# A change to a kernel

A Trainium2 kernel in raw Bass. Each change is traced through the code before it is run; then its result is given, and at the end why.

## The inputs

From the reference program:

~~~python
D_MODEL = 1024
BATCH = 1
SEQ = 512
DEPTH = 2
GRID_W = 64
CTX_LEN = 256
HEAD_DIM = 64
N_GROUPS = 4
GROUP_WIDTH = D_MODEL // N_GROUPS
MIX_WIDTH = N_GROUPS * GROUP_WIDTH
N_HEADS = GROUP_WIDTH // HEAD_DIM
N_KV_HEADS = N_HEADS // 2
KV_WIDTH = N_KV_HEADS * HEAD_DIM
WIN = 128
BLOCK = 128
NA_ROWS = 8
NA_COLS = 16
HGRN_CHUNK = 64
D_FF = 256 * ((8 * D_MODEL // 3 + 255) // 256)
CONV_W = 3
ROPE_BASE = 10000.0
ALPHA = (2 * DEPTH) ** 0.25
BETA = (8 * DEPTH) ** -0.25
EPS = 1e-6
IN_SPLIT = (GROUP_WIDTH, KV_WIDTH, KV_WIDTH,
            GROUP_WIDTH, KV_WIDTH, KV_WIDTH,
            GROUP_WIDTH, GROUP_WIDTH, GROUP_WIDTH, GROUP_WIDTH, GROUP_WIDTH,
            GROUP_WIDTH, GROUP_WIDTH, GROUP_WIDTH)
IN_WIDTH = sum(IN_SPLIT)
kernel_name = 'hybrid_parallel_groups_dit_block'
_drawn_inputs = setup_inputs
def setup_inputs(seed: int = 0) -> dict:
    key = jax.random.key(seed)
    ks = jax.random.split(key, 19)
    f32 = jnp.float32
    nrm = lambda k, shape, s: jax.random.normal(k, shape, f32) * s
    return {
        'x': nrm(ks[0], (BATCH, SEQ, D_MODEL), 1.0),
        'c': nrm(ks[1], (BATCH, D_MODEL), 1.0),
        'ctx': nrm(ks[2], (BATCH, CTX_LEN, D_MODEL), 1.0),
        'c_ctx': nrm(ks[3], (D_MODEL,), 1.0),
        'w_mod': nrm(ks[4], (DEPTH, D_MODEL, 6 * D_MODEL), 0.5 * D_MODEL ** -0.5),
        'b_mod': nrm(ks[5], (DEPTH, 6 * D_MODEL), 0.02),
        'w_in': nrm(ks[6], (DEPTH, D_MODEL, IN_WIDTH), D_MODEL ** -0.5),
        'w_out': nrm(ks[7], (DEPTH, MIX_WIDTH, D_MODEL), BETA * MIX_WIDTH ** -0.5),
        'ln_g': 1.0 + nrm(ks[8], (DEPTH, 2, D_MODEL), 0.02),
        'ln_b': nrm(ks[9], (DEPTH, 2, D_MODEL), 0.02),
        'attn_sink': nrm(ks[10], (DEPTH, N_HEADS), 1.0),
        'qk_norm': 1.0 + nrm(ks[11], (DEPTH, 2, HEAD_DIM), 0.02),
        'hgrn_lb_logits': nrm(ks[12], (2, DEPTH, GROUP_WIDTH), 1.0),
        'hgrn_onorm': 1.0 + nrm(ks[13], (DEPTH, GROUP_WIDTH), 0.02),
        'na_rpb': nrm(ks[14], (DEPTH, N_HEADS, 2 * NA_ROWS - 1, 2 * NA_COLS - 1), 0.1),
        'ffn_w_up': nrm(ks[15], (DEPTH, D_MODEL, 2 * D_FF), D_MODEL ** -0.5),
        'ffn_conv_w': nrm(ks[16], (DEPTH, CONV_W, 2 * D_FF), CONV_W ** -0.5),
        'ffn_conv_b': nrm(ks[17], (DEPTH, 2 * D_FF), 0.02),
        'ffn_w_down': nrm(ks[18], (DEPTH, D_FF, D_MODEL), BETA * D_FF ** -0.5),
    }
def setup_inputs(seed=0):
    import zlib
    import numpy as np
    out = dict(_drawn_inputs(seed))
    spreads = {}
    factors = {'ctx': 6.257,
     'c_ctx': 2.754,
     'b_mod': 5.721,
     'attn_sink': 64.0,
     'qk_norm': 8.0,
     'hgrn_lb_logits': 8.0,
     'hgrn_onorm': 47.695,
     'na_rpb': 64.0,
     'ffn_conv_b': 8.0}
    for name, (base, spread) in spreads.items():
        noise = np.random.default_rng([zlib.crc32(name.encode()), seed]).standard_normal(out[name].shape)
        drawn = base * np.exp(spread * noise) if base else spread * noise
        out[name] = jnp.asarray(drawn.astype(out[name].dtype))
    for name, factor in factors.items():
        out[name] = (out[name] * factor).astype(out[name].dtype)
    return out
~~~

## The kernel

This version passes the check below. Parts that the changes do not touch are left out, as marked.

~~~python
import concourse.bass as bass
from concourse import mybir
from contextlib import ExitStack
import math
D_MODEL, SEQ, CTX, DEPTH = 1024, 512, 256, 2
P = 128
KT = D_MODEL // P
TOK = SEQ + CTX
NLT, NCT = SEQ // P, CTX // P
NT = NLT + NCT
HEADS, HD = 4, 64
D_FF = 256 * ((8 * D_MODEL // 3 + 255) // 256)
FT = D_FF // P
ALPHA = (2 * DEPTH) ** 0.25
EPS = 1e-6
SCALE = HD ** -0.5
NEG = -1e30
LEVELS = 7
GRID_W, NA_ROWS, NA_COLS = 64, 8, 16
BIAS_ROWS = 2 * NA_ROWS - 2
SLOT = 2048
RING = 3
ACT_LEVELS = 2
KDN = 4
DN_GROUPS = -(-FT // KDN)
QA, KVA, QB, KVB, QC, IC, FCF, FCB, GC, QD, KD, VD = range(12)
IN_ORDER = (QC, GC, IC, FCF, FCB, QA, KVA, QB, KVB, QD, KD, VD)
FEATURE = (QC, FCF, FCB, QD, KD)
LATENT_ONLY = (QA, QB, QC, GC, QD)
OWN_SLOTS = 9
MOD_FIRST = 8
# ... lines 32 to 42 left out
        nxt = list(range(24)) if l + 1 < DEPTH else []
# ... lines 44 to 51 left out
STREAM = weight_stream()
SLOT_AT = {key: n for n, key in enumerate(STREAM)}
def ring_plan():
    last, count, plan, place = {}, [0] * RING, [], 0
    for n, (kind, l, _, _) in enumerate(STREAM):
        place = (place + 1) % RING
        if place == 0 and (kind in ("up", "down") or (kind == "mod" and l > 0)):
            place = 1
        count[place] += 1
        plan.append((place, count[place], last.get(place)))
        last[place] = n
    return plan
PLAN = ring_plan()
ENTRY = 2 * TOK + 2 * 512
def hybrid_backbone(nc, weights, x, ctx_in, consts, masks, params, bias_d, ln_rows, out):
    f32, u8 = mybir.dt.float32, mybir.dt.uint8
    f32r = mybir.dt.float32r
    ALU, ACT, AX = mybir.AluOpType, mybir.ActivationFunctionType, mybir.AxisListType.X
    stack = ExitStack()
    starts = {}
    def sb(name, cols, dt=f32):
        starts[name] = nc.sbuf_base
        return stack.enter_context(nc.sbuf_tensor(name, [P, cols], dt))
    def sem(name):
        return stack.enter_context(nc.semaphore(name))
    with stack:
        H = sb("H", NT * D_MODEL)
        X = sb("X", KT * TOK)
        U = sb("U", 21504)
        W = sb("W", 9984)
        WR = sb("WR", RING * SLOT)
        CN = sb("CN", 1024)
        MK = sb("MK", 2 * LEVELS * 64, u8)
        PR = sb("PR", 1312)
        MOD = sb("MOD", DEPTH * 96)
        SC = sb("SC", 104)
        ST = sb("ST", 4 * 32 + 64 + 64)
        PS = [stack.enter_context(nc.psum_tensor(f"PS{i}", [P, 1024], f32)) for i in range(4)]
        XH = nc.alloc_sbuf_tensor_at("XH", [P, KT * TOK], f32r, offset=starts["X"])
        XL = nc.alloc_sbuf_tensor_at("XL", [P, KT * TOK], f32r, offset=starts["U"] + 4 * FT * TOK)
        EU = nc.alloc_sbuf_tensor_at("EU", [P, 8 * ENTRY], f32r, offset=starts["U"])
        EW = nc.alloc_sbuf_tensor_at("EW", [P, 2 * ENTRY], f32r, offset=starts["W"] + 4 * 6656)
        WS = nc.alloc_sbuf_tensor_at("WS", [P, 2 * SLOT], f32r, offset=starts["W"] + 4 * 7680)
        def bank(n, cols=512):
            return PS[n // 2][:, (n % 2) * 512:(n % 2) * 512 + cols]
# ... lines 97 to 103 left out
        def uview(at, blocks, cols):
            return U[:, at:at + blocks * cols].rearrange("p (b c) -> p b c", b=blocks)
        cq, ci = uview(0, 2, TOK), uview(1536, NT, 256)
# ... lines 107 to 112 left out
        g3 = uview(0, FT, TOK)
        ident = CN[:, 0:128]
        cosv = CN[:, 128:384].rearrange("p (t d) -> p t d", t=NLT)
        sinv = CN[:, 384:640].rearrange("p (t d) -> p t d", t=NLT)
        amask = CN[:, 640:1024]
        mk4 = MK[:, :].rearrange("p (d m t) -> p d m t", d=2, m=LEVELS)
        cvec = PR[:, 0:16]
        bmod = PR[:, 16:112].rearrange("p (l j) -> p l j", l=DEPTH)
# ... lines 121 to 132 left out
        mhalf = SC[:, 64:64 + 32]
        mod3 = MOD[:, :].rearrange("p (l j v) -> p l j v", l=DEPTH, j=48)
        ring = WR[:, :].rearrange("p (r c) -> p r c", r=RING)
        raw = W[:, 0:1536].rearrange("p (r c) -> p r c", r=3)
        rot = W[:, 1536:3072].rearrange("p (r c) -> p r c", r=3)
        ra = W[:, 3072:3584]
        rb = W[:, 3584:4096]
        rss = W[:, 4096:4112]
        maccs = [W[:, a:a + 1024].rearrange("p (r v c) -> p r v c", r=2, v=2) for a in (5120, 6144)]
        macc_of = lambda mac: maccs[mac > 24 - MOD_FIRST][:, mac % 2]
        EX = [W[:, i * 1152:(i + 1) * 1152].rearrange("p (e t) -> p e t", e=9) for i in range(2)]
        QE = [W[:, 2304 + i * 1024:2304 + (i + 1) * 1024] for i in range(2)]
        QL = [q[:, P:].rearrange("p (m h t) -> p m h t", m=LEVELS, h=2) for q in QE]
        KE = [W[:, 4352 + i * 1024:4352 + (i + 1) * 1024].rearrange("p (e t) -> p e t", e=8) for i in range(2)]
        YB = [W[:, 6400 + i * 256:6400 + (i + 1) * 256] for i in range(2)]
        QK = [W[:, 6912 + i * 128:6912 + (i + 1) * 128] for i in range(2)]
        KB = [W[:, 7424 + i * 128:7424 + (i + 1) * 128] for i in range(4)]
        CB = [W[:, 7936 + i * 128:7936 + (i + 1) * 128] for i in range(2)]
        AT = [[W[:, 8192 + (2 * d + i) * 256:8192 + (2 * d + i + 1) * 256].rearrange("p (h t) -> p h t", h=2)
               for i in range(2)] for d in range(2)]
        SS = W[:, 9216:9728].rearrange("p (d b v) -> p d b v", d=2, b=2)
        KDT = [W[:, 9728 + i * 128:9728 + (i + 1) * 128] for i in range(2)]
        osq = W[:, 0:1536]
        PB = [W[:, i * 768:(i + 1) * 768] for i in range(3)]
        PT = [W[:, 2304 + i * 768:2304 + (i + 1) * 768] for i in range(2)]
        OB = [W[:, 3840 + i * 256:3840 + (i + 1) * 256] for i in range(2)]
# ... lines 159 to 166 left out
        DEC = ST[:, 216:220]
# ... lines 168 to 179 left out
        dve_step = sem("dve_step")
# ... lines 181 to 208 left out
        qe = sem("qe")
        ke = sem("ke")
        maps = sem("maps")
        kdt = sem("kdt")
        kd_in = sem("kd_in")
        atd = sem("atd")
        o_sum = sem("o_sum")
        kv_sum = sem("kv_sum")
# ... lines 217 to 247 left out
        def has_ctx(l):
            return l + 1 < DEPTH
        def tiles(l):
            return NT if has_ctx(l) else NLT
# ... lines 252 to 354 left out
        LAG = 2
# ... lines 356 to 424 left out
        def ga_before(m):
            return sum(4 if has_ctx(l) else 2 for l, _ in res[:m])
        def ro_parts(n):
            return sum(4 if has_ctx(l) else 2 for l in range(n))
        def flat_end(l):
            return [o for o in flat if o.a.l <= l][-1].done
# ... lines 431 to 462 left out
        def split_parts(q, nt):
            e = q.entry
            return (e[:, 0:nt * P], e[:, TOK:TOK + nt * P]), (e[:, 2 * TOK:2 * TOK + 512], e[:, 2 * TOK + 512:])
        def rows_of(q):
            return ring[:, PLAN[SLOT_AT[q.key]][0], (q.k % KDN) * 512:(q.k % KDN) * 512 + 512]
        def before_up(l):
            n = max(n for n in range(SLOT_AT["up", l, 0, 0]) if PLAN[n][0] == 0)
            return release[STREAM[n]]
        def wait_all(eng, *pairs):
            for s, v in pairs:
                if v > 0:
                    eng.wait_ge(s, v)
        def att_end(l):
            return len([a for a in atts if a.l <= l])
        def unit_end(l):
            us = [u for u in units if u.l <= l]
            return len(us), sum(u.out for u in us), sum(u.state for u in us)
        def mods_done(l):
            return 24 * (l + 1)
        def half_slot(u):
            return ring[:, PLAN[SLOT_AT[u.key]][0], :].rearrange("p (k h c) -> p k h c", k=KT, h=2)[:, :, u.half, :]
        def turned(u):
            return PS[1 + u.g % 2][:, LEVELS * P:(LEVELS + 1) * P]
        block = stack.enter_context(nc.Block())
        @block.sync
        def _(sp):
            for dst, src in ((PR[:, 0:1248], params), (CN[:, :], consts), (W[:, 0:2 * LEVELS * 64], masks)):
                sp.dma_start(dst, src).then_inc(consts_in, 16)
            sp.dma_start(h3[:, 0:NLT, :], x.rearrange("(t p) d -> p t d", p=P)).then_inc(h_in, 16)
            sp.dma_start(h3[:, NLT:NT, :], ctx_in.rearrange("(t p) d -> p t d", p=P)).then_inc(h_in, 16)
            for n, key in enumerate(STREAM):
                place, count, before = PLAN[n]
                if before is not None:
                    sp.wait_ge(*release[STREAM[before]])
                if place == 0 and key[1] > 0 and STREAM[before][1] < key[1]:
                    sp.wait_ge(acc_sum, 2 * tiles_before[2 * key[1]])
                half = key[0] == "down" and key[3] == DN_GROUPS - 1 and FT % KDN
                cols = (FT % KDN) * 512 if half else SLOT
                sp.dma_start(ring[:, place, 0:cols], weights[n, :, 0:cols]).then_inc(w_arrived[place], 16)
        @block.tensor
        def _(pe):
            def slot(key):
                place, count, _ = PLAN[SLOT_AT[key]]
                pe.wait_ge(w_arrived[place], 16 * count)
                return ring[:, place, :]
            def mod_products(wk, b):
                for jj in range(2):
                    for k in range(KT):
                        mm = pe.matmul(bank(b)[:, 2 * jj:2 * jj + 2], wk[:, k, jj * P:(jj + 1) * P], scv[:, k, :],
                                       start=(k == 0), stop=(k == KT - 1))
                mm.then_inc(mod_sum, 1)
            def mod_sums(mac, out4):
                pe.wait_ge(mac_done, mac)
                for jj in range(2):
                    for v in range(2):
                        mm = pe.matmul(out4[:, 2 * jj + v:2 * jj + v + 1], macc_of(mac)[:, v, jj * P:(jj + 1) * P], ones,
                                       start=True, stop=True)
                mm.then_inc(mod_sum, 1)
# ... lines 521 to 555 left out
            def projections(l, js):
                for j in js:
# ... lines 558 to 578 left out
                    for q in j.turns:
# ... lines 580 to 584 left out
                        if q.slot in (QA, QB):
                            for g in range(2):
                                for i in range(2):
                                    mm = pe.transpose(tb[:, g * 256 + i * P:g * 256 + (i + 1) * P],
                                                      r3[:, i, g * P:(g + 1) * P], ident)
                        else:
                            for i in range(2):
                                mm = pe.transpose(tb[:, i * P:(i + 1) * P], r3[:, i, 0:P], ident)
                        mm.then_inc(rot_tp, 1)
            def hgrn(l):
                us = units_of[l]
                wait_all(pe, (mod_done, own_of[l][-1].after[1]), (qk_in, max(j.r for j in jobs_of[l] if j.rope) + 1))
                def score_maps(u):
                    par = u.g % 2
                    pe.wait_ge(qe, u.no + 1)
                    pe.wait_ge(zeroed, l + 1)
                    for m in range(LEVELS):
                        mm = pe.matmul(PS[1 + par][:, m * P:(m + 1) * P], KE[par][:, m, :],
                                       QL[par][:, m, :, :].rearrange("p h t -> p (h t)"), start=True, stop=True)
                    mm.then_inc(maps, 1)
                def turn_keys(u):
                    pe.transpose(turned(u), KE[u.g % 2][:, 7, :], ident).then_inc(kdt, 1)
                def outputs(u):
                    vslice = ci[:, u.t, u.b * P:(u.b + 1) * P]
                    if u.out:
                        ob = bank(7)
                        pe.wait_ge(atd, u.no + 1)
                        if u.no >= 1:
                            pe.wait_ge(o_out, u.no)
                        if u.step >= 1:
                            prev = [w for w in us if w.d == u.d and w.b == u.b and w.step == u.step - 1][0]
                            pe.wait_ge(s_new, prev.ns + 1)
                        pe.matmul(ob[:, P:P + 2], QK[u.g % 2], sel, start=True, stop=True)
                        for hh in range(2):
                            oh = ob[:, hh * 64:(hh + 1) * 64]
                            pe.matmul(oh, QE[u.g % 2][:, 0:P], SS[:, u.d, u.b, hh * 64:(hh + 1) * 64],
                                      start=True, stop=False)
                            mm = pe.matmul(oh, AT[u.d][u.no % 2][:, hh, :], vslice[:, hh * 64:(hh + 1) * 64],
                                           start=False, stop=True)
                        mm.then_inc(o_sum, 1)
                    if u.state:
                        pe.wait_ge(kd_in, u.ns + 1)
                        if u.ns >= 1:
                            pe.wait_ge(s_new, u.ns)
                        pe.matmul(bank(6)[:, 0:P], KDT[u.ns % 2], vslice, start=True, stop=True).then_inc(kv_sum, 1)
                for i in range(len(us) + 1):
                    if i < len(us):
                        u = us[i]
                        pe.wait_ge(ke, u.g + 1)
                        if i >= 2:
                            if us[i - 2].out:
                                pe.wait_ge(atd, us[i - 2].no + 1)
                            if us[i - 2].state:
                                pe.wait_ge(kd_in, us[i - 2].ns + 1)
                        if u.out:
                            score_maps(u)
# ... lines 641 to 656 left out
            def attention(l):
# ... lines 658 to 661 left out
                def scores(a):
# ... lines 663 to 671 left out
                    if a.hi > a.lo:
                        pe.matmul(sbk[:, 0:(a.hi - a.lo) * P], q, kk[:, a.lo * P:a.hi * P], start=True, stop=True)
                    pe.matmul(sbk[:, 512:512 + CTX], q, kk[:, SEQ:TOK], start=True, stop=True).then_inc(sc_sum, 1)
                def turn(o):
                    if o.prev:
# ... lines 677 to 688 left out
                def values(a):
                    if a.h == 0 and a.quad - atts_of[l][0].quad >= 2:
                        pe.wait_ge(o_norm, a.quad - 1)
                    last = a.p_items[-1]
                    wait_all(pe, (pt_act, last.done[0]), (pt_dve, last.done[1]))
                    ob = bank(6 + a.quad % 2)[:, a.h * 64:(a.h + 1) * 64]
                    vc = slice(a.h * 64, a.h * 64 + 64) if a.grp == "D" else slice((a.h // 2) * 64, (a.h // 2) * 64 + 64)
                    for i, kt in enumerate(a.keys):
                        mm = pe.matmul(ob, PT[a.g % 2][:, i * P:(i + 1) * P], vv[a.grp][:, kt, vc],
                                       start=(i == 0), stop=(i == len(a.keys) - 1))
                    mm.then_inc(o_pv, 1)
# ... lines 700 to 729 left out
                def product(job, t, q):
                    acts, rows = split_parts(q, tiles(l))
                    for n, (a, b) in enumerate(((0, 0), (0, 1), (1, 0))):
                        mm = pe.matmul(bank((job + 4) % 8), acts[a][:, t * P:(t + 1) * P], rows[b],
                                       start=(q.k == 0 and n == 0), stop=(q.k == total - 1 and n == 2))
                    return mm
                def first_use(job):
                    if 4 <= job < 8:
                        pe.wait_ge(ga_in, ga_before(m + 1))
                    if job >= 8:
                        pe.wait_ge(acc_read, base + job - 8 + 1)
# ... lines 741 to 789 left out
        def _(act):
            steps = [0]
            def step(ins):
                steps[0] += 1
                ins.then_inc(act_step, 1)
                act.wait_ge(act_step, steps[0])
# ... lines 796 to 799 left out
            def modulate_latent(m):
                l, j0, _ = stages[m]
                act.wait_ge(mod_done, MOD_FIRST if m == 0 else mods_done(l))
                for k in range(KT):
                    act.wait_ge(tp_lat, KT * m + k + 1)
                    to = x3[:, k, 0:SEQ]
                    if m % 2:
                        to = xv[:, k % 2, :]
                        if k >= 2:
                            act.wait_ge(x_low, KT * (m // 2) + k - 1)
                    act.activation(to, bank(k % 2), ACT.Identity, bias=mod3[:, l, j0 + k, 0:1],
                                   scale=mod3[:, l, j0 + 8 + k, 0:1]).then_inc(x_lat, 1)
            def take_projections(l, js):
                dest = {QC: lambda a: cq[:, a, :], FCF: lambda a: cz[0][:, a, :], FCB: lambda a: cz[1][:, a, :],
                        QD: lambda a: qT["D"][:, a, :]}
                tok_dest = {IC: ci, GC: cg, VD: vv["D"]}
                for j in js:
                    if j.kind != "mod":
                        act.wait_ge(job_sum, j.sum)
                        ps3 = bank(j.bank).rearrange("p (i c) -> p i c", i=2)
                        if j.slot == KD:
                            lo, hi = (0, SEQ) if j.b == 0 else (SEQ, TOK)
                            act.wait_ge(padded, l + 1)
                            for hh in range(2):
                                rows = slice(64 * hh, 64 * hh + 64)
                                ins = act.activation(kT["D"][rows, 2 * j.a + hh, lo:hi], bank(j.bank)[rows, 0:hi - lo], ACT.Copy)
                        elif j.kind == "feat":
                            lo, hi = (0, SEQ) if j.b == 0 else (SEQ, TOK)
                            func, sc = {QC: (ACT.Silu, 1.0), FCF: (ACT.Exp, -1.0), FCB: (ACT.Exp, -1.0)}.get(
                                j.slot, (ACT.Copy, 1.0))
                            ins = act.activation(dest[j.slot](j.a)[:, lo:hi], bank(j.bank)[:, 0:hi - lo], func, scale=sc)
                        elif j.rope:
                            if j.slot in (KVA, KVB):
                                v = vv["A" if j.slot == KVA else "B"]
                                act.activation(v[:, 2 * j.a:2 * j.a + 2, :], ps3[:, :, P:], ACT.Copy)
                            if j.r >= 3:
                                act.wait_ge(roped, j.r - 2)
                            ins = act.activation(raw[:, j.r % 3, :], bank(j.bank), ACT.Copy)
                        else:
                            ins = act.activation(tok_dest[j.slot][:, 2 * j.a:2 * j.a + 2, :], ps3,
                                                 ACT.Silu if j.slot == GC else ACT.Copy)
                        ins.then_inc(job_act, 1)
                    for q in j.turns:
                        act.wait_ge(rot_tp, q.r + 1)
                        grp = "A" if q.slot in (QA, KVA) else "B"
                        tb = bank(6 + q.r % 2)
                        cols = slice(q.a * 256, q.a * 256 + 256)
                        if q.slot in (QA, QB):
                            ins = act.activation(qT[grp][:, :, cols], tb.rearrange("p (g t) -> p g t", g=2), ACT.Copy)
                        else:
                            act.wait_ge(padded, l + 1)
                            for hh in range(2):
                                rows = slice(64 * hh, 64 * hh + 64)
                                ins = act.activation(kT[grp][rows, hh, cols], tb[rows, 0:256], ACT.Copy)
                        ins.then_inc(qk_in, 1)
            def hgrn(l):
                us = units_of[l]
                act.preload_act_table_set("natural_log_exp_and_others")
                for i in range(-3, len(us)):
                    if 0 <= i + 3 < len(us):
                        u = us[i + 3]
                        act.wait_ge(yk, u.g + 1)
                        act.activation(YB[u.g % 2], YB[u.g % 2], ACT.Ln).then_inc(lnr, 1)
                    if 0 <= i + 2 < len(us):
                        u = us[i + 2]
                        last = (P - 1, 0)[u.d]
                        act.wait_ge(subs, u.g + 1)
                        if u.g >= 2:
                            act.wait_ge(ke, u.g - 1)
                        if u.g >= 2 and units[u.g - 2].out:
                            act.wait_ge(qe, units[u.g - 2].no + 1)
                        if u.ns >= 4:
                            act.wait_ge(s_new, u.ns - 3)
                        E, cb = EX[u.g % 2], CB[u.g % 2]
                        if u.out:
                            for m in range(ACT_LEVELS):
                                w = P >> m
                                for n in range(P // w):
                                    ref = n * w + w // 2 - 1 + u.d
                                    act.activation(E[:, 1 + m, n * w:(n + 1) * w], cb[:, n * w:(n + 1) * w], ACT.Abs,
                                                   bias=cb[:, ref:ref + 1], scale=-1.0)
                            step(act.activation(E[:, 1 + ACT_LEVELS:8, :], E[:, 1 + ACT_LEVELS:8, :], ACT.Abs))
                            act.activation(E[:, 0, :], cb, ACT.Exp)
                            act.activation(E[:, 1:8, :], E[:, 1:8, :], ACT.Exp, scale=-1.0)
                        act.activation(DEC[:, u.g % 4:u.g % 4 + 1], cb[:, last:last + 1], ACT.Exp)
                        act.activation(E[:, 8, :], cb, ACT.Exp, bias=cb[:, last:last + 1], scale=-1.0).then_inc(expd, 1)
                    if i >= 0 and us[i].state:
                        u = us[i]
                        act.wait_ge(kdt, u.ns + 1)
                        if u.ns >= 2:
                            act.wait_ge(kv_sum, u.ns - 1)
                        act.activation(KDT[u.ns % 2], turned(u), ACT.Copy).then_inc(kd_in, 1)
                    take_projections(l, beside.get((l, i - 1), []))
                for i in (len(us) - 1, len(us)):
                    take_projections(l, beside[l, i])
                n = 0
                for b in range(2):
                    for lo, hi in ((0, NLT), (NLT, tiles(l))):
                        if hi > lo:
                            act.wait_ge(ro_tp, ro_parts(l) + n + 1)
                            act.activation(x3[:, 4 + b, lo * P:hi * P], bank(n)[:, 0:(hi - lo) * P],
                                           ACT.Copy).then_inc(ro_in, 1)
                            n += 1
                act.dma_start(biasv, bias_d[l]).then_inc(bias_in, 16)
            def attention(l):
                au = atts_of[l]
                for i in range(len(au) + LAG + 3):
                    if i < len(au):
                        a = au[i]
                        sbk, pb = PS[a.g % 2], PB[a.g % 3]
                        nl = (a.hi - a.lo) * P
                        s4 = stat[:, a.quad % 4]
# ... lines 912 to 925 left out
                    for o in items_at[l, i]:
# ... lines 927 to 930 left out
                        if o.kind == "p":
                            if o.a.g - au[0].g >= 2:
                                act.wait_ge(o_pv, o.a.g - 1)
                            act.activation(PT[o.a.g % 2][:, o.lo * P:o.hi * P], tb[:, 0:(o.hi - o.lo) * P],
                                           ACT.Copy).then_inc(pt_act, 1)
                        else:
                            k0 = {"A": 0, "B": 2, "D": 6}[o.a.grp]
                            act.activation(x3[:, k0:k0 + 2, o.a.t * P:(o.a.t + 1) * P],
                                           tb[:, 0:256].rearrange("p (k t) -> p k t", k=2),
                                           ACT.Copy).then_inc(pt_act, 1)
            def gates(m):
                l, i = res[m]
                base = ga_before(m)
                n = 0
                for v in range(2 if has_ctx(l) else 1):
                    for hf in range(2):
                        act.wait_ge(ga_sum, base + n + 1)
                        if n == 0:
                            act.dma_start(lnp, ln_rows[2 * l + i].partition_broadcast(P)).then_inc(ln_in, 16)
                        act.activation(gav[:, v, hf * 512:(hf + 1) * 512], bank(2 * v + hf), ACT.Copy).then_inc(ga_in, 1)
                        n += 1
                src = (x3, g3)[i]
                if i == 0:
                    wait_all(act, (pt_act, flat_end(l)[0]), (ro_in, ro_parts(l + 1)))
                for q in k_tiles[m]:
# ... lines 956 to 959 left out
                    acts, rows = split_parts(q, tiles(l))
                    act.activation(acts[0], src[:, q.k, 0:tiles(l) * P], ACT.Copy).then_inc(tile_high, 1)
                    act.activation(rows[0], rows_of(q), ACT.Copy).then_inc(tile_high, 1)
            def ffn(l):
                n = TOK if has_ctx(l) else SEQ
                def gate(j):
                    jg = FT * l + j
                    act.wait_ge(conv_done, 2 * jg + 1)
                    if jg >= 2:
                        act.wait_ge(hid_ready, jg - 1)
                    act.activation(sl[jg % 2][:, 0:n], at[jg % 2][:, 0:n], ACT.Silu).then_inc(gate_ready, 1)
                act.wait_ge(*before_up(l))
                real = [u for u in ups_of[l] if u.kind == "up"]
                def high_part(u):
                    if u.half == 0:
                        act.wait_ge(w_arrived[PLAN[SLOT_AT[u.key]][0]], 16 * PLAN[SLOT_AT[u.key]][1])
                    if u.c >= 2:
                        act.wait_ge(up_sum, u.c - 1)
                    act.activation(ws5[:, u.c % 2, 0], half_slot(u), ACT.Copy).then_inc(w_high, 1)
                high_part(real[0])
                high_part(real[1])
# ... lines 981 to 1008 left out
        def _(dve):
            steps = [0]
            def mark(ins):
                steps[0] += 1
                ins.then_inc(dve_step, 1)
            def step(ins):
                mark(ins)
                dve.wait_ge(dve_step, steps[0])
# ... lines 1017 to 1054 left out
            step(dve.tensor_copy(MK[:, :], W[:, 0:2 * LEVELS * 64]))
            def mod_out(l, i, src):
                b = bmod[:, l, 2 * i:2 * i + 2].unsqueeze(2).broadcast_to([P, 2, 2])
                o = mod3[:, l, 2 * i:2 * i + 2, :]
                s3 = src[:, 0:4].rearrange("p (j v) -> p j v", j=2)
                if 4 <= i < 8 or 16 <= i < 20:
                    step(dve.tensor_tensor(o, s3, b, ALU.add))
                    dve.tensor_scalar(o, o, 1.0, None, ALU.add).then_inc(mod_done, 1)
                else:
                    dve.tensor_tensor(o, s3, b, ALU.add).then_inc(mod_done, 1)
# ... lines 1065 to 1087 left out
            def rotate(j):
# ... lines 1089 to 1135 left out
                for i in range(2):
# ... lines 1137 to 1146 left out
                    for f in range(2):
                        ins = dve.tensor_tensor(b5[:, :, :, f, :], s5[:, :, :, 1 - f, :],
                                                t5[:, :, f, :].unsqueeze(1).broadcast_to([P, heads, 2, HD // 4]), ALU.mult)
                        mark(ins)
                dve.wait_ge(dve_step, steps[0])
# ... lines 1152 to 1163 left out
                    elif j.is_e:
                        lo, hi = (0, SEQ) if j.b == 0 else (SEQ, TOK)
                        d = 0 if j.slot == FCF else 1
                        z = cz[d][:, j.a, lo:hi]
                        e = 2 * d + j.a
                        dve.wait_ge(job_act, j.after[0])
                        step(dve.tensor_scalar(z, z, 1.0, None, ALU.add))
                        step(dve.reciprocal(z, z))
                        dve.tensor_scalar(z, z, oml4[:, l, e:e + 1], lb4[:, l, e:e + 1], ALU.mult,
                                          ALU.add).then_inc(e_in, 1)
                    elif j.rope:
                        rotate(j)
            def later(a, u, w):
                return a.rearrange("p (n f t) -> p n f t", f=2, t=w)[:, :, 1 - u.d, :]
            def hgrn(l):
                us = units_of[l]
                dve.wait_ge(rot_tp, max(j.r for j in jobs_of[l] if j.rope) + 1)
                step(dve.memset(W[:, 2304:4352], 0.0))
                dve.memset(W[:, 8192:9728], 0.0).then_inc(zeroed, 1)
                dve.wait_ge(zeroed, l + 1)
                for i in range(-2, len(us) + 1):
                    if 0 <= i + 2 < len(us):
                        u = us[i + 2]
                        E, cb, ln = EX[u.g % 2], CB[u.g % 2], YB[u.g % 2]
                        dve.wait_ge(lnr, u.g + 1)
                        if u.g >= 2:
                            dve.wait_ge(expd, u.g - 1)
                            dve.wait_ge(ke, u.g - 1)
                            dve.wait_ge(subs, u.g)
                            if units[u.g - 2].out:
                                dve.wait_ge(qe, units[u.g - 2].no + 1)
                        r = slice(None, None, 1 - 2 * u.d)
                        scan = dve.tensor_tensor_scan(cb[:, r], ln[:, 0:P][:, r], ln[:, P:2 * P][:, r], 0.0,
                                                      ALU.add, ALU.add)
                        if not u.out:
                            scan.then_inc(subs, 1)
                        else:
                            step(scan)
                            for m in range(ACT_LEVELS, LEVELS):
                                half = P >> (m + 1)
                                ref = half - 1 + u.d
                                c3 = cb.rearrange("p (n w) -> p n w", w=2 * half)
                                ins = dve.tensor_tensor(E[:, 1 + m, :].rearrange("p (n w) -> p n w", w=2 * half), c3,
                                                        c3[:, :, ref:ref + 1].broadcast_to([P, P // (2 * half), 2 * half]),
                                                        ALU.subtract)
                            ins.then_inc(subs, 1)
                    nxt = us[i + 1] if 0 <= i + 1 < len(us) and us[i + 1].out else None
                    cur = us[i] if 0 <= i < len(us) and us[i].out else None
                    if nxt:
                        u = nxt
                        dve.wait_ge(expd, u.g + 1)
                        if u.no >= 2:
                            dve.wait_ge(o_sum, u.no - 1)
                        dve.tensor_tensor(QE[u.g % 2][:, 0:P], EX[u.g % 2][:, 0, :], cq[:, u.b, u.t * P:(u.t + 1) * P],
                                          ALU.mult)
                    if cur:
                        u = cur
                        if u.no >= 2:
                            dve.wait_ge(o_sum, u.no - 1)
                        dve.wait_ge(maps, u.no + 1)
                        maps4 = PS[1 + u.g % 2][:, 0:LEVELS * P].rearrange("p (m h c) -> p m h c", m=LEVELS, h=2)
                    for m in range(LEVELS):
                        w = P >> (m + 1)
                        if nxt:
                            for hh in range(2):
                                rows = slice(64 * hh, 64 * hh + 64)
                                ins = dve.tensor_tensor(
                                    QL[nxt.g % 2][rows, m, hh, :].rearrange("p (n t) -> p n t", t=w),
                                    later(EX[nxt.g % 2][rows, 1 + m, :], nxt, w),
                                    later(cq[rows, nxt.b, nxt.t * P:(nxt.t + 1) * P], nxt, w), ALU.mult)
                            if m == LEVELS - 1:
                                ins.then_inc(qe, 1)
                        if cur:
                            if m >= 1:
                                dve.wait_ge(dve_step, steps[0])
                            if (m + 1) * P > 512 >= m * P and u.state:
                                dve.wait_ge(kd_in, u.ns + 1)
                            dst = AT[u.d][u.no % 2].rearrange("p h (n f t) -> p h n f t", f=2, t=w)[:, :, :, 1 - u.d, :]
                            src = maps4[:, m, :, :].rearrange("p h (n t) -> p h n t", t=w)
                            msk = mk4[:, u.d, m, :].rearrange("p (n t) -> p n t", t=w).unsqueeze(1)
                            ins = dve.copy_predicated(dst, msk.broadcast_to([P, 2, 64 // w, w]), src)
                            if m < LEVELS - 1:
                                mark(ins)
                            else:
                                ins.then_inc(atd, 1)
                    if cur:
                        dve.wait_ge(atd, u.no + 1)
                    if i >= 1:
                        u = us[i - 1]
                        if u.out:
                            dve.wait_ge(o_sum, u.no + 1)
# ... lines 1255 to 1259 left out
                            if u.d == 1:
                                step(dve.tensor_tensor(o, base, o, ALU.add))
                                base = o
                            for hh in range(2):
                                c = slice(64 * hh, 64 * hh + 64)
                                ins = dve.scalar_tensor_tensor(o[:, c], ci[:, u.t, u.b * P + 64 * hh:u.b * P + 64 * hh + 64],
                                                               ob[:, P + hh:P + hh + 1], base[:, c], ALU.mult, ALU.add)
                            ins.then_inc(o_out, 1)
                        if u.state:
                            dve.wait_ge(kv_sum, u.ns + 1)
                            if u.ns >= 1:
                                dve.wait_ge(s_new, u.ns)
                            for hh in range(2):
                                rows, cols = slice(64 * hh, 64 * hh + 64), slice(64 * hh, 64 * hh + 64)
                                s = SS[rows, u.d, u.b, cols]
                                ins = dve.scalar_tensor_tensor(s, s, DEC[rows, u.g % 4:u.g % 4 + 1], bank(6)[rows, cols],
                                                               ALU.mult, ALU.add)
# ... lines 1277 to 1367 left out
                def normalise(t):
                    b = bnb[:, (tb + t) % 3, :]
                    dve.wait_ge(rstd_ready, tb + t + 1)
                    step(dve.scalar_tensor_tensor(h3[:, t, :], h3[:, t, :], b[:, 12:13], lnp[:, 0:1024], ALU.subtract,
                                                  ALU.mult))
                    dve.scalar_tensor_tensor(h3[:, t, :], h3[:, t, :], b[:, 14:15], lnp[:, 1024:2048], ALU.mult,
                                             ALU.add).then_inc(ln_done, 1)
                def low_parts(qs):
                    for q in qs:
                        dve.wait_ge(tile_high, 2 * q.q + 1)
                        high, low = split_parts(q, nt)[0]
                        dve.tensor_tensor(low, (x3, g3)[i][:, q.k, 0:nt * P], high, ALU.subtract).then_inc(acts_low, 1)
# ... lines 1380 to 1444 left out
        def _(pool):
            steps = [0]
            def step(ins):
                steps[0] += 1
                ins.then_inc(pool_step, 1)
                pool.wait_ge(pool_step, steps[0])
            roots = [0]
            pool.wait_ge(halves, 1)
            def head_roots(l):
                for j in jobs_of[l]:
                    if j.rope and j.slot in (QB, KVB):
                        heads = 4 if j.slot == QB else 2
                        pool.wait_ge(ss_ready, roots[0] + 1)
                        for i in range(2):
                            ins = pool.tensor_tensor(rss[:, 8 + 4 * i:8 + 4 * i + heads], rss[:, 4 * i:4 * i + heads],
                                                     mhalf[:, 0:heads], ALU.pow)
                        ins.then_inc(root_ready, 1)
                        roots[0] += 1
            def hgrn(l):
                us = units_of[l]
                pool.wait_ge(e_in, e_end[l])
                for i in range(-3, len(us)):
                    if 0 <= i + 3 < len(us):
                        u = us[i + 3]
                        f = cz[u.d][:, u.b, u.t * P:(u.t + 1) * P]
                        y = YB[u.g % 2]
                        if u.g >= 2:
                            pool.wait_ge(subs, u.g - 1)
                        if u.g >= 4:
                            pool.wait_ge(ke, u.g - 3)
                        pool.tensor_scalar(y[:, 0:P], f, 2.0 ** -60, None, ALU.max)
                        step(pool.tensor_scalar(y[:, P:2 * P], f, 2.0 ** -60, 2.0 ** 60, ALU.min, ALU.mult))
                        pool.tensor_scalar(y[:, P:2 * P], y[:, P:2 * P], 2.0 ** -63, None, ALU.max)
                        pool.tensor_scalar(KB[u.g % 4], f, -1.0, 1.0, ALU.mult, ALU.add).then_inc(yk, 1)
                    if 0 <= i + 1 < len(us):
                        u = us[i + 1]
                        pool.wait_ge(expd, u.g + 1)
                        pool.wait_ge(yk, u.g + 1)
                        if u.g >= 2:
                            w = units[u.g - 2]
                            if w.out:
                                pool.wait_ge(o_sum, w.no + 1)
                            if w.state:
                                pool.wait_ge(kdt, w.ns + 1)
                        lo = 0 if u.out else 7
                        if u.out:
                            pool.tensor_tensor(QK[u.g % 2], cq[:, u.b, u.t * P:(u.t + 1) * P], KB[u.g % 4], ALU.mult)
                        pool.tensor_tensor(KE[u.g % 2][:, lo:8, :], EX[u.g % 2][:, 1 + lo:9, :],
                                           KB[u.g % 4].unsqueeze(1).broadcast_to([P, 8 - lo, P]), ALU.mult).then_inc(ke, 1)
                n = 2 * tiles(l) * 2
                pool.wait_ge(ro_sq, l + 1)
                step(pool.tensor_scalar(ross[:, 0:n], ross[:, 0:n], 1.0 / HD, EPS, ALU.mult, ALU.add))
                pool.tensor_tensor(ross[:, 0:n], ross[:, 0:n], mhalf[:, 0:n], ALU.pow).then_inc(ro_rstd, 1)
            def layer_norm(m):
                l, i = res[m]
                nt, tb = tiles(l), tiles_before[m]
                for q in k_tiles[m]:
                    pool.wait_ge(tile_high, 2 * q.q + 2)
                    high, low = split_parts(q, nt)[1]
                    pool.tensor_tensor(low, rows_of(q), high, ALU.subtract).then_inc(rows_low, 1)
                for t in range(nt):
                    b = bnb[:, (tb + t) % 3, :]
                    pool.wait_ge(bn_ready, tb + t + 1)
                    step(pool.tensor_scalar(b[:, 14:15], b[:, 13:14], EPS, None, ALU.add))
                    pool.tensor_tensor(b[:, 14:15], b[:, 14:15], mhalf[:, 0:1], ALU.pow).then_inc(rstd_ready, 1)
# ... lines 1510 to 1517 left out
                def low_part(u):
                    pool.wait_ge(w_high, u.c + 1)
                    pool.tensor_tensor(ws5[:, u.c % 2, 1], half_slot(u), ws5[:, u.c % 2, 0],
                                       ALU.subtract).then_inc(w_low, 1)
# ... lines 1522 to 1530 left out
            def pad_keys(l):
                if l:
                    pool.wait_ge(acc_sum, 2 * tiles_before[2 * l])
                    pool.wait_ge(rstd_ready, tiles_before[2 * l])
                for g in "ABD":
                    for hh in range(2):
                        ins = pool.memset(kT[g][64 * (1 - hh):64 * (1 - hh) + 64, hh::2, :], 0.0)
                ins.then_inc(padded, 1)
# ... lines 1539 to 1556 left out
    rows = lambda a: a.reshape(NLT, P, HD).transpose(1, 0, 2).reshape(P, -1)
# ... lines 1558 to 1568 left out
def kernel(x, c, ctx, c_ctx, w_mod, b_mod, w_in, w_out, ln_g, ln_b, attn_sink, qk_norm, hgrn_lb_logits,
# ... lines 1570 to 1573 left out
    A = np.asarray
# ... lines 1575 to 1610 left out
    aps = [nc.dram_tensor(f"in_{k}", v.shape, mybir.dt.from_np(v.dtype), kind="ExternalInput").ap()
           for k, v in arrays.items()]
    out = nc.dram_tensor("out_h", (SEQ, D_MODEL), mybir.dt.float32, kind="ExternalOutput").ap()
# ... lines 1614 to 1617 left out
~~~

## The check

Each version is built for the chip and then run in the instruction-level simulator with its race detector on. The run must end, and the outputs must be finite and agree with the reference within bounds. A version can fail by a data race, a semaphore race, a deadlock, NaN or inf, wrong values, a read of memory that it has not written, or a refusal by the build. The simulator fills memory that was never written with NaN and refuses most reads of bytes that still belong to an earlier tile.

## Change 1, to the kernel above

~~~diff
--- before.py
+++ after.py
@@ -142,7 +142,7 @@
         macc_of = lambda mac: maccs[mac > 24 - MOD_FIRST][:, mac % 2]
         EX = [W[:, i * 1152:(i + 1) * 1152].rearrange("p (e t) -> p e t", e=9) for i in range(2)]
         QE = [W[:, 2304 + i * 1024:2304 + (i + 1) * 1024] for i in range(2)]
-        QL = [q[:, P:].rearrange("p (m h t) -> p m h t", m=LEVELS, h=2) for q in QE]
+        QL = [q[:, P:].rearrange("p (m t) -> p m t", m=LEVELS) for q in QE]
         KE = [W[:, 4352 + i * 1024:4352 + (i + 1) * 1024].rearrange("p (e t) -> p e t", e=8) for i in range(2)]
         YB = [W[:, 6400 + i * 256:6400 + (i + 1) * 256] for i in range(2)]
         QK = [W[:, 6912 + i * 128:6912 + (i + 1) * 128] for i in range(2)]
@@ -481,8 +481,12 @@
             return 24 * (l + 1)
         def half_slot(u):
             return ring[:, PLAN[SLOT_AT[u.key]][0], :].rearrange("p (k h c) -> p k h c", k=KT, h=2)[:, :, u.half, :]
-        def turned(u):
-            return PS[1 + u.g % 2][:, LEVELS * P:(LEVELS + 1) * P]
+        def maps_of(u, hh):
+            return bank(2 + 2 * (u.g % 2) + hh)[:, 0:LEVELS * 64]
+        def turned(u, hh):
+            return bank(2 + 2 * (u.g % 2) + hh)[:, LEVELS * 64:LEVELS * 64 + 64]
+        def later(a, u, w):
+            return a.rearrange("p (n f t) -> p n f t", f=2, t=w)[:, :, 1 - u.d, :]
         block = stack.enter_context(nc.Block())
         @block.sync
         def _(sp):
@@ -599,11 +603,17 @@
                     pe.wait_ge(qe, u.no + 1)
                     pe.wait_ge(zeroed, l + 1)
                     for m in range(LEVELS):
-                        mm = pe.matmul(PS[1 + par][:, m * P:(m + 1) * P], KE[par][:, m, :],
-                                       QL[par][:, m, :, :].rearrange("p h t -> p (h t)"), start=True, stop=True)
+                        w = P >> (m + 1)
+                        for hh in range(2):
+                            rows = slice(64 * hh, 64 * hh + 64)
+                            mm = pe.matmul(maps_of(u, hh)[:, m * 64:(m + 1) * 64], KE[par][rows, m, :],
+                                           later(QL[par][rows, m, :], u, w), start=True, stop=True)
                     mm.then_inc(maps, 1)
                 def turn_keys(u):
-                    pe.transpose(turned(u), KE[u.g % 2][:, 7, :], ident).then_inc(kdt, 1)
+                    for hh in range(2):
+                        rows = slice(64 * hh, 64 * hh + 64)
+                        mm = pe.transpose(turned(u, hh), KE[u.g % 2][rows, 7, :], ident[rows, rows])
+                    mm.then_inc(kdt, 1)
                 def outputs(u):
                     vslice = ci[:, u.t, u.b * P:(u.b + 1) * P]
                     if u.out:
@@ -883,12 +893,6 @@
                             act.activation(E[:, 1:8, :], E[:, 1:8, :], ACT.Exp, scale=-1.0)
                         act.activation(DEC[:, u.g % 4:u.g % 4 + 1], cb[:, last:last + 1], ACT.Exp)
                         act.activation(E[:, 8, :], cb, ACT.Exp, bias=cb[:, last:last + 1], scale=-1.0).then_inc(expd, 1)
-                    if i >= 0 and us[i].state:
-                        u = us[i]
-                        act.wait_ge(kdt, u.ns + 1)
-                        if u.ns >= 2:
-                            act.wait_ge(kv_sum, u.ns - 1)
-                        act.activation(KDT[u.ns % 2], turned(u), ACT.Copy).then_inc(kd_in, 1)
                     take_projections(l, beside.get((l, i - 1), []))
                 for i in (len(us) - 1, len(us)):
                     take_projections(l, beside[l, i])
@@ -1173,12 +1177,9 @@
                                           ALU.add).then_inc(e_in, 1)
                     elif j.rope:
                         rotate(j)
-            def later(a, u, w):
-                return a.rearrange("p (n f t) -> p n f t", f=2, t=w)[:, :, 1 - u.d, :]
             def hgrn(l):
                 us = units_of[l]
                 dve.wait_ge(rot_tp, max(j.r for j in jobs_of[l] if j.rope) + 1)
-                step(dve.memset(W[:, 2304:4352], 0.0))
                 dve.memset(W[:, 8192:9728], 0.0).then_inc(zeroed, 1)
                 dve.wait_ge(zeroed, l + 1)
                 for i in range(-2, len(us) + 1):
@@ -1214,32 +1215,29 @@
                         dve.wait_ge(expd, u.g + 1)
                         if u.no >= 2:
                             dve.wait_ge(o_sum, u.no - 1)
-                        dve.tensor_tensor(QE[u.g % 2][:, 0:P], EX[u.g % 2][:, 0, :], cq[:, u.b, u.t * P:(u.t + 1) * P],
-                                          ALU.mult)
+                        dve.tensor_tensor(QE[u.g % 2].rearrange("p (e t) -> p e t", e=8), EX[u.g % 2][:, 0:8, :],
+                                          cq[:, u.b, u.t * P:(u.t + 1) * P].unsqueeze(1).broadcast_to([P, 8, P]),
+                                          ALU.mult).then_inc(qe, 1)
+                    if 0 <= i < len(us) and us[i].state:
+                        u = us[i]
+                        dve.wait_ge(kdt, u.ns + 1)
+                        if u.ns >= 2:
+                            dve.wait_ge(kv_sum, u.ns - 1)
+                        both = PS[1 + u.g % 2].rearrange("p (h c) -> p h c", h=2)[:, :, LEVELS * 64:LEVELS * 64 + 64]
+                        dve.tensor_copy(KDT[u.ns % 2].rearrange("p (h c) -> p h c", h=2), both).then_inc(kd_in, 1)
                     if cur:
                         u = cur
                         if u.no >= 2:
                             dve.wait_ge(o_sum, u.no - 1)
                         dve.wait_ge(maps, u.no + 1)
-                        maps4 = PS[1 + u.g % 2][:, 0:LEVELS * P].rearrange("p (m h c) -> p m h c", m=LEVELS, h=2)
+                        maps4 = PS[1 + u.g % 2].rearrange("p (h m c) -> p h m c", h=2, c=64)
                     for m in range(LEVELS):
                         w = P >> (m + 1)
-                        if nxt:
-                            for hh in range(2):
-                                rows = slice(64 * hh, 64 * hh + 64)
-                                ins = dve.tensor_tensor(
-                                    QL[nxt.g % 2][rows, m, hh, :].rearrange("p (n t) -> p n t", t=w),
-                                    later(EX[nxt.g % 2][rows, 1 + m, :], nxt, w),
-                                    later(cq[rows, nxt.b, nxt.t * P:(nxt.t + 1) * P], nxt, w), ALU.mult)
-                            if m == LEVELS - 1:
-                                ins.then_inc(qe, 1)
                         if cur:
                             if m >= 1:
                                 dve.wait_ge(dve_step, steps[0])
-                            if (m + 1) * P > 512 >= m * P and u.state:
-                                dve.wait_ge(kd_in, u.ns + 1)
                             dst = AT[u.d][u.no % 2].rearrange("p h (n f t) -> p h n f t", f=2, t=w)[:, :, :, 1 - u.d, :]
-                            src = maps4[:, m, :, :].rearrange("p h (n t) -> p h n t", t=w)
+                            src = maps4[:, :, m, :].rearrange("p h (n t) -> p h n t", t=w)
                             msk = mk4[:, u.d, m, :].rearrange("p (n t) -> p n t", t=w).unsqueeze(1)
                             ins = dve.copy_predicated(dst, msk.broadcast_to([P, 2, 64 // w, w]), src)
                             if m < LEVELS - 1:
~~~

### Trace

1. The hunks in order.
 - `QL` becomes seven blocks of 128 columns behind the first 128 of each `QE`.
 - `maps_of` is added and `turned` takes a head at shared scope, and `later` moves there. Head hh uses bank 2+2*(g%2)+hh, columns 0:448 for maps and 448:512 for turned keys.
 - PE `score_maps` and `turn_keys` split into 64-row products.
 - ACT loses the KDT copy and its `kdt` and `kv_sum` waits.
 - DVE loses the memset of W[2304:4352], builds all of `QE` in one multiply with `qe`, takes over the KDT copy with `kd_in`, and reads `maps4` as (h m c).

2. Layout. `QE` has 1024 columns, which is 8 × 128. Its first block is E[0] times q, and its next seven are E[1..7] times q. `QL=q[:, P:]` has 896 = 7 × 128 columns, so level m meets E[1+m], as before. At m=0, w=64 and `later` gives one run of 64. At m=3, w=8 and it gives 8 runs of 8. At m=6, w=1 and it gives 64 single elements at step 2. Each is 64 moving columns, matching the 64-column output.

3. Do the values stay equal? Previously each head's moving block was zero on the other head's rows. Now the contraction covers only rows 64hh:64hh+64 of `KE` and `QL`, so those zero terms are simply omitted. `KE[par][rows, m, :]` has 128 columns, so the output still has 128 partitions. Column c is the same later-half token as before. `maps4[:, :, m, :]` selects h*512 + m*64 + c, which is exactly `maps_of(u,hh)[:, m*64+c]`. The destination and mask remain [P,2,64/w,w]. The maps agree.

4. Is there a never-written read after the memset goes? The multiply writes all 1024 columns for every output unit. Its `EX[:, 0:8]` is written by ACT whenever `u.out`: `E[:,0]` by Exp, and `E[:,1:8]` by Abs followed by Exp. `dve.wait_ge(expd, u.g + 1)` precedes the multiply. `SS` and `AT` keep their memset of 8192:9728. `KDT` starts at 9728 and was not cleared before either; the two-half copy fills all 128 columns. No hole appears.

5. Does the removed clear also remove protection from `rot`, `ra` and `rb`, which share these columns? The `rot_tp` wait for the last rope job remains ahead of the loop. PE has then read the rotated data, which required the rotation to finish. The multiply comes later still, so the old readers are closed. The removed `step` also waited for earlier marks, but `steps[0]` stays consistent because each later wait uses the current count. At m=0 `AT` is protected by `zeroed` and `o_sum`, and later levels still wait for `dve_step`.

6. WAR on `QE`. Before unit no=2, `o_sum >= 1` says output 0 finished. PE issued that unit's maps before its output, and PE matmuls complete in program order. The old write of `QE[:,0:P]` had this same bound, and it now covers the added columns. The early `qe` increment sits on the only instruction reading EX[0:8]. ACT's and DVE's `qe` waits before reusing EX are therefore still valid. `ke` separately covers Pool's reads.

7. The transpose. Head 1 reads `KE[64:128,7,:]`, with `ident[64:128,64:128]`, a 64×64 identity on the same start partition. The output is 128×64 in columns 448:512, inside one bank. Both halves rearranged as (h c) give the old 128 feature columns. PE starts partitions at 0 and 64, which are legal row groups. `kdt` rides on the second transpose, and PE's completion order makes it cover the first.

8. Can row tiles collide? The Trainium skill's PSUM page, "PSUM bank collisions raise a hardware error", says different row tiles must not write one bank at once. For g even, head 0 writes bank 2 and head 1 bank 3; for g odd, the banks are 4 and 5. The turned keys use the same head-to-bank map. The tiles never share a bank within a unit. Reuse two units later waits for `atd` and `kd_in`.

9. PE against DVE. The new transpose dirties both banks of the pair, whereas the old one touched only the upper bank. Would DVE read bank 2 while PE transposes into it? For a state unit, DVE first does `dve.wait_ge(kdt, u.ns + 1)`, then copies, and only then reads maps. A unit without state has no use for turned keys, though the guard on `turn_keys` lies in omitted lines. ACT no longer reads the pair, so dropping the m=4 `kd_in` wait opens nothing.

10. KDT reuse. For ns=0 and 1 no wait is needed within the pair. For ns=2, `kv_sum >= 1` says the product reading KDT[0] is complete. PE waits `kd_in >= ns+1`, now produced solely by DVE. One producer in order leaves no ambiguous count.

11. Deadlock by hand. DVE at i=-1 makes QE for unit 0. PE at i=0 waits `ke` and `qe`, then makes maps and the transpose. DVE at i=0 makes QE 1, waits `kdt >= 1`, copies, and folds the maps to `atd`. At i=5, DVE's `kdt` needs PE iteration 5, which needs unit 5's `ke`, `qe` from DVE iteration 4, and unit 3's `atd` and `kd_in`. Unit 5's `ke` needs `o_sum` of unit 3, reached from DVE iteration 3. If PE emits outputs of unit 4 before the transpose, its `atd` and `kd_in` came from iteration 4 too. At the last i there is no nxt, and the extra iteration consumes `o_sum`. An output unit previously reached `kdt` transitively through the m=4 wait. The hidden PE lines cannot be fully checked, but no printed cycle exists.

12. Lost ACT waits. Its CB and EX writes still wait `subs`, `ke`, `qe`, and DEC waits `s_new`. Side projections wait `job_sum`. At the layer's end PE's last state product waits `kd_in`, so attention's later writes of PS[1] follow DVE's last read.

13. Operand legality. The copy has one PSUM input and an SBUF output. The advanced details of the Trainium skill allow one instruction to read several PSUM banks. `copy_predicated` has a single PSUM tensor. `PS[...].rearrange` is called directly on the tensor, a form the programming model displays. The moving operand is 3-D against a 2-D output of equal size; the element counts match, but the builder's exact shape check is not visible. That remains a small refusal risk.

14. No fault follows from the printed lines. The riskiest new access is PE's transpose into both map banks beside DVE's map reads, closed by `dve.wait_ge(kdt, u.ns + 1)`. The removed zero fill is closed by the 64-row contraction. The forecast is a pass, with residual doubt over builder shape checks and the omitted PE order.

Verdict before the run: it passes the check (chance of passing: 82 in 100).

### Result

The version passed the check.

## Why change 1 passed

A near version failed with a data race:

~~~text
PsumBankConflict: PSUM bank conflict (core 0): Activation READ(PS1) and the earlier DVE READ(PS1) both use PSUM bank 2, partitions 0-31, and nothing orders them: the earlier instruction is DVE instruction #467 and engine Activation is only synchronized with DVE instructions through #464.
Prior Instruction I-15310 : DVE CopyPredicated wait:S[dve_step]>=352 out=[dt.float32@W_set+8224:[[9984, 128], [64, 4], [1, 32]]] in=[dt.uint8@MK_set+64:[[896, 128], [0, 2], [1, 64]], dt.float32@PS1_set+64:[[1024, 128], [512, 2], [1, 64]]]  update:S[dve_step]++1
[cut]
~~~

From that version to this one:

~~~diff
--- before.py
+++ after.py
@@ -894,11 +894,4 @@
                         act.activation(DEC[:, u.g % 4:u.g % 4 + 1], cb[:, last:last + 1], ACT.Exp)
                         act.activation(E[:, 8, :], cb, ACT.Exp, bias=cb[:, last:last + 1], scale=-1.0).then_inc(expd, 1)
-                    if i >= 0 and us[i].state:
-                        u = us[i]
-                        act.wait_ge(kdt, u.ns + 1)
-                        if u.ns >= 2:
-                            act.wait_ge(kv_sum, u.ns - 1)
-                        both = PS[1 + u.g % 2].rearrange("p (h c) -> p h c", h=2)[:, :, LEVELS * 64:LEVELS * 64 + 64]
-                        act.activation(KDT[u.ns % 2].rearrange("p (h c) -> p h c", h=2), both, ACT.Copy).then_inc(kd_in, 1)
                     take_projections(l, beside.get((l, i - 1), []))
                 for i in (len(us) - 1, len(us)):
@@ -1226,4 +1219,11 @@
                                           cq[:, u.b, u.t * P:(u.t + 1) * P].unsqueeze(1).broadcast_to([P, 8, P]),
                                           ALU.mult).then_inc(qe, 1)
+                    if 0 <= i < len(us) and us[i].state:
+                        u = us[i]
+                        dve.wait_ge(kdt, u.ns + 1)
+                        if u.ns >= 2:
+                            dve.wait_ge(kv_sum, u.ns - 1)
+                        both = PS[1 + u.g % 2].rearrange("p (h c) -> p h c", h=2)[:, :, LEVELS * 64:LEVELS * 64 + 64]
+                        dve.tensor_copy(KDT[u.ns % 2].rearrange("p (h c) -> p h c", h=2), both).then_inc(kd_in, 1)
                     if cur:
                         u = cur
@@ -1231,6 +1231,4 @@
                             dve.wait_ge(o_sum, u.no - 1)
                         dve.wait_ge(maps, u.no + 1)
-                        if u.state:
-                            dve.wait_ge(kdt, u.ns + 1)
                         maps4 = PS[1 + u.g % 2].rearrange("p (h m c) -> p h m c", h=2, c=64)
                     for m in range(LEVELS):
~~~

The change puts turned keys at columns 448:512 of both banks of a pair, beside head maps in 0:448. It could most easily have broken where one engine evacuates keys while another folds maps. The near version did: ACT ran `act.activation(KDT[u.ns % 2]...)` over both banks while DVE ran `copy_predicated`. The message names bank 2, partitions 0-31, Activation READ(PS1) against DVE CopyPredicated at `PS1_set+64` with head step 512, which is level 1, and Activation ordered only through DVE #464, not #467. DVE's `dve.wait_ge(kdt, u.ns + 1)` there ordered it after PE's transposes, not against ACT.

The passing version issues `dve.tensor_copy(KDT[u.ns % 2]...)` on DVE before the level loop. Both readers are then one engine, so no two-engine bank access arises from them; the `kdt` wait before the copy still covers PE's writes.

In the original kernel the keys sat in 896:1024, the upper bank only. Levels 0 to 3 read the lower bank, and `dve.wait_ge(kd_in, u.ns + 1)` stood before level 4.

The rule comes from the message and the Trainium skill's PSUM page: two engines must not access one bank and quadrant together, reads against reads included.

On a chip. No chip run of this version is shown, and a pass in the simulator leaves that open.

The trace in hindsight. The forecast was right. Step 9 decided it: "ACT no longer reads the pair"; step 14 instead ranks PE against DVE as riskiest.

Step 6, "the only instruction reading EX[0:8]": Pool's `KE` multiply also reads blocks 1 to 7, as its last sentence admits.

Step 12, "Its CB and EX writes": ACT writes `EX` but only reads `cb`; the DVE scan writes it. Also "waits `kd_in`, so attention's later writes": `kd_in` fires before DVE's map reads; `pe.wait_ge(atd, u.no + 1)` orders those.

The pass settles step 13's shape doubt for the builder, and shows step 11's hidden PE order did not deadlock. Steps 9, 11 leaned on left-out PE lines.

To carry over. When a PSUM relayout puts data read by two engines into the same bank and quadrant, check that a semaphore orders those reads against each other, or that one engine does both; a wait on the PE producer orders neither reader against the other.
